# A change to a kernel

A Trainium2 kernel in raw Bass. Each change is traced through the code before it is run; then its result is given, and at the end why.

## The inputs

From the reference program:

~~~python
D_MODEL = 1024
BATCH = 1
SEQ = 1024
DEPTH = 1
CHUNK = 64
Q_BLOCK = 128
SGU_CHUNK = 128
HEAD_DIM = 64
D_ATTN = D_MODEL // 2
N_ATTN_HEADS = D_ATTN // HEAD_DIM
D_SGU = D_MODEL // 2
SGU_GROUP_DIM = 64
N_SGU_GROUPS = D_SGU // SGU_GROUP_DIM
D_MIX = D_ATTN + D_SGU
D_IN = 3 * D_ATTN + N_ATTN_HEADS + 2 * D_SGU
D_FF = -(-8 * D_MODEL // (3 * 256)) * 256
EPS = 1e-6
CTX_LEN = 256
GRID_W = 64
N_HEADS = 16
N_KV_HEADS = 4
GROUP = N_HEADS // N_KV_HEADS
HEAD_DIM_2 = D_MODEL // N_HEADS
ATTN_WIDTH = N_HEADS * HEAD_DIM_2
KV_WIDTH = N_KV_HEADS * HEAD_DIM_2
WINDOW = 128
ROPE_BASE = 10000.0
CONV_WIDTH = D_MODEL
CONV_SIZE = 3
N_EXPERTS = 16
EXPERT_FF = D_MODEL
CAPACITY_FACTOR = 2
N_MOD = 6
IN_WIDTH = ATTN_WIDTH + 2 * KV_WIDTH + 3 * CONV_WIDTH + 2 * D_MODEL
NEG_INF = -1e30
_drawn_inputs = setup_inputs
def setup_inputs(seed=0):
    out = dict(first_inputs(seed))
    for name, value in second_inputs(seed + 1).items():
        if name != "x":
            out[name + "_2"] = value
    return out
def setup_inputs(seed=0):
    import zlib
    import numpy as np
    out = dict(_drawn_inputs(seed))
    spreads = {}
    factors = {'sgu_ln_g': 4.874,
     'sgu_ln_b': 8.0,
     'ctx_2': 20.699,
     'b_mod_2': 3.038,
     'norm1_g_2': 7.39,
     'attn_sink_2': 8.0,
     'norm2_g_2': 51.621,
     'final_norm_g_2': 7.518,
     'c_ctx_2': 5.181,
     'w_proj_attn_2': 3.121}
    for name, (base, spread) in spreads.items():
        noise = np.random.default_rng([zlib.crc32(name.encode()), seed]).standard_normal(out[name].shape)
        drawn = base * np.exp(spread * noise) if base else spread * noise
        out[name] = jnp.asarray(drawn.astype(out[name].dtype))
    for name, factor in factors.items():
        out[name] = (out[name] * factor).astype(out[name].dtype)
    return out
~~~

## The kernel

This version passes the check below. Parts that the changes do not touch are left out, as marked.

~~~python
from contextlib import ExitStack
import numpy as np
import concourse.bass as bass
from concourse import mybir
F32 = mybir.dt.float32
F32R = mybir.dt.float32r
U32 = mybir.dt.uint32
ALU = mybir.AluOpType
ACT = mybir.ActivationFunctionType
AX = mybir.AxisListType
KB = 256
EPS = 1e-6
# ... lines 13 to 15 left out
AR0 = 48
SHARED = {
    "pe_once": "f_acc vec_turned kc_acc ws_turned sg_acc top_turned top_reversed tn_turned pc_acc",
    "act_once": "act_in kc_out_a ws_out_a sink_exp rows_out",
    "dve_once": "setup_bs setup_vec gate gate_c kc_out_v ws_masked ws_out_v zb_clear rows_sum rows_gain "
# ... lines 21 to 27 stand in the diff
    "scaled_v": "x_scaled at_scaled_v zu_scaled_v xt1_scaled xt1_diff_v",
    "scaled_p": "at_scaled_p xt1_diff_p",
    "high": "x_high at_high zu_high xn2_high h_high md_high tn_high o2_high y_high m2_high xe_high hb_high",
    "low": "x_low at_low zu_low xn2_low h_low o2_low y_low m2_low hb_low xe_low md_low tn_low",
    "s_acc": "s1_acc s2_acc", "s_max": "s1_max s2_max", "s_exp": "s1_exp s2_exp",
    "p_turned": "p1_turned p2_turned", "p_out_a": "p1_out_a p2_out_a", "p_out_v": "p1_out_v p2_out_v",
    "o_acc": "o1_acc o2_acc", "o_out": "o1_out o2_out",
# ... lines 35 to 37 left out
    "act_route": "lt_out lg_exp act_table x3T_out_a x3_scaled rank_value last_column last_softmax xe_raw top_number top_copied",
    "dve_route": "lt_taken hx2 x3T_out_v x3_gated x3_half~ rank_column softmax_scale rank_slots rank_compared rank_own ranked",
    "load1": "x_in1 e_raw2 h_in1 q_in1", "load2": "x_in2 e_raw3 h_in2 q_in2", "load3": "x_in3 e_raw4 h_in3 q_in3", "load4": "x_in4 e_raw5 h_in4 q_in4",
    "load5": "x_in5 e_raw6 h_in5 q_in5", "load6": "x_in6 e_raw7 h_in6 q_in6", "load7": "x_in7 e_raw8 h_in7 q_in7",
    "load8": "cb_in0 e_raw9 wd_in0 xr_in0", "load9": "cb_in1 e_raw10 wd_in1 xr_in1",
    "load0": "x_in0 h_in0 q_in0", "load10": "cs_in ws_in wd_in2 k_in", "mod0": "mod_raw0 wd_in3 y_back0", "mod1": "mod_raw1 wd_in4 y_back1", "ln_dma": "ln_in wd_in5 grow_in",
    "xast0": "xa_st0 dn_add_T0 rope_st0", "xast1": "xa_st1 dn_add_Tb rope_st1", "xast2": "xa_st2 dn_add_Tc rope_st2",
    "xhst0": "xh_st0 dn_add_S0 x2n_st0", "xhst1": "xh_st1 dn_add_Sb x2n_st1", "xhst2": "xh_st2 dn_add_Sc",
    "w_raw0": "w_raw0 rest_in", "w_raw1": "w_raw1 aside1", "x_dma": "wd_in6", "y_dma": "wd_in7", "st0": "y_st0 h_st0 pc_st0", "st1": "y_st1 h_st1 pc_st1",
    "gl0": "gl0 ct_in1", "gl1": "gl1 ct_in2",
    "x_row_sums": "x1_half x2_half", "rope_step": "rope_swap rope_cos rope_sin",
}
SEM_OF = {event: sem for sem, events in SHARED.items() for event in events.split()}
class Marks:
    def __init__(self, new_sem):
        self.new_sem, self.sems, self.count, self.value = new_sem, {}, {}, {}
# ... lines 54 to 63 left out
    def then_inc(self, sem, by):
        return self
class Engine:
    def __init__(self, name, e, marks):
        self.name, self.e, self.marks, self.seen = name, e, marks, {}
        self.turn, self.freed, self.kept = 0, [None] * 8, ()
    def did(self, name, *key):
        return self._counted(name, key, 1)
    def landed(self, name, *key):
        return self._counted(name, key, 16)
# ... lines 74 to 80 left out
    def wait_ge(self, name, *key):
        m = self.marks
        if self.e is None:
            return
        value = m.value[(name, *key)] if key or name[-1] != "~" else m.counted(name)
        sem = m.sem(name)
        if self.seen.get(sem.name, 0) < value:
            self.e.wait_ge(sem, value)
            self.seen[sem.name] = value
    def bank(self, *freed_by):
        while self.turn % 8 in self.kept:
            self.turn += 1
        b = self.turn % 8
        self.turn += 1
# ... lines 95 to 116 left out
    def tensor_copy(self, o, i):
        return Unsent() if self.e is None else self.e.tensor_copy(o, i)
# ... lines 119 to 140 left out
    def dma_start(self, o, i):
        return Unsent() if self.e is None else self.e.dma_start(o, i)
# ... lines 143 to 152 left out
def cols(ap, n):
    return ap.unsqueeze(2).to_broadcast([ap.shape[0], ap.shape[1], n])
def wrows(w, c0, n, k0=0, nk=8):
    return w[k0 * 128:(k0 + nk) * 128, c0:c0 + n].rearrange("(k p) n -> p k n", p=128)
def tile128(i):
    return slice(i * 128, (i + 1) * 128)
def half512(h):
    return slice(h * 512, (h + 1) * 512)
# ... lines 161 to 166 left out
):
    ctx = ExitStack()
    with ctx:
        def sb(name, shape, dt=F32):
            return ctx.enter_context(nc.sbuf_tensor(name, shape, dt))
        def new_sem(name):
            return ctx.enter_context(nc.semaphore(name))
        x1_dram, x2_dram, xh_dram, xa_dram, y_dram, sa_dram, sc_dram = (
# ... lines 175 to 180 stand in the diff
        rows_dram = nc.dram_tensor("rows_scratch", [2, 6144], F32, kind="Internal").ap()
        mod_dram = nc.dram_tensor("mod_scratch", [2, 6144], F32, kind="Internal").ap()
        base = -(-nc.sbuf_base // 32) * 32
        sb("M", [128, int(SLAB * KB)])
# ... lines 185 to 213 left out
        WT = []
# ... lines 215 to 249 left out
        ST = [("g", 0), ("k", 0), ("g", 1), ("q", 0), ("g", 2), ("q", 1), ("g", 3), ("q", 2), ("q", 3)] + [
            p for j in range(4) for p in (("b", j), ("u", 2 * j), ("u", 2 * j + 1))] + [("g", j) for j in range(4, 8)]
        for kind, j in ST:
            if kind == "k":
                feat(w2, 1024)
            elif kind == "q":
# ... lines 256 to 259 left out
            elif kind == "b":
                feat(w2, 2560 + 256 * j)
            elif kind == "u":
# ... lines 263 to 265 left out
        W_PC = len(WT)
# ... lines 267 to 287 left out
        def w_load(sp, n):
            parts, nk, cols_, _ = WT[n]
            if n >= 2:
                sp.wait_ge("w_low", n - 2)
            for place, src in parts:
                sp.dma_start(place(w_raw(n)), src).then_inc(*sp.landed(f"w_raw{n % 2}", n))
# ... lines 294 to 351 left out
        def ps(sem, *key):
            return PS[:, bank_of.get((sem, *key), 0), :]
# ... lines 354 to 375 left out
        def sums4(dve, h0, two, ss=None, sq=None):
            ss, sq = ssum if ss is None else ss, ssq if sq is None else sq
            s4 = slice(h0, h0 + 4)
# ... lines 379 to 397 left out
        def setup_sp(sp):
            for i in range(NT):
                sp.dma_start(X[:, i, :], x[0, tile128(i), :]).then_inc(*sp.landed(f"x_in{i}", "x"))
                if i == 3:
                    w_load(sp, W_QK[0])
            w_load(sp, W_F)
# ... lines 404 to 413 left out
        def setup_act(act):
            rows = [(mix_norm_g[0], 8), (out_norm_g[0], 8), (ffn_norm_g[0], 8), (c_2[0], 8), (c_ctx_2, 8)]
            r0 = 0
            for v, n in rows:
# ... lines 418 to 549 left out
        def cb_load(sp, p):
# ... lines 551 to 554 left out
            sp.dma_start(cbp[p % 2], c_dram[2 * p:2 * p + 2, :].partition_broadcast(128)).then_inc(*sp.landed(f"cb_in{p % 2}", p))
        def in_sp(sp):
            for n in range(W_V, W_V + 2):
                w_load(sp, n)
            cb_load(sp, 0)
            cb_load(sp, 1)
            for n in range(W_QK[1], W_Z + 1):
                w_load(sp, n)
            cb_load(sp, 2)
            w_load(sp, W_Z + 1)
            cb_load(sp, 3)
            w_load(sp, W_Z + 2)
            w_load(sp, W_Z + 3)
            sp.wait_ge("o1_acc", 31)
            sp.dma_start(wsn, w_s[0].rearrange("g i j -> i g j")).then_inc(*sp.landed("ws_in"))
            sp.dma_start(lng, sgu_ln_g.partition_broadcast(128).rearrange("p a n -> p (a n)")).then_inc(*sp.landed("ln_in"))
            sp.dma_start(lnb, sgu_ln_b.partition_broadcast(128).rearrange("p a n -> p (a n)")).then_inc(*sp.landed("ln_in"))
            w_load(sp, W_O)
        def in_pe(pe):
# ... lines 574 to 580 left out
            pe.turn = 0
# ... lines 582 to 593 left out
        def in_dve(dve):
# ... lines 595 to 606 left out
            dve.tensor_tensor_scan(cTk[0:8], one[0:8].to_broadcast([8, 1024]), ctmp[0:8], 0.0, ALU.mult, ALU.add).then_inc(
# ... lines 608 to 620 left out
        rinv = sm(16)
# ... lines 622 to 639 left out
        def qk1(pe, s):
# ... lines 641 to 647 left out
            for c0 in range(0, n, 512):
                wd = min(512, n - c0)
                for a in range(2):
                    hp = slice(64 * a, 64 * a + 64)
# ... lines 652 to 654 left out
        def turn1(pe, s, c):
            p, i, n = step1(s)
            f, m = chunks1(s)[c]
            b = 4 + pe.turn % 2
            pe.turn += 1
# ... lines 660 to 680 left out
        def turn_o1(pe, g):
            b = 4 + pe.turn % 2
            pe.turn += 1
# ... lines 684 to 783 left out
        def o1_scale(dve, g):
# ... lines 785 to 787 left out
            dve.tensor_tensor(at8[:, i0:i0 + 4, tile128(g // 2)].rearrange("p i (a d) -> p i a d", d=64),
                              ps("o1_turned", g).rearrange("p (i a d) -> p i a d", a=2, d=64),
                              rinv1.rearrange("p (i a) -> p i a", a=2).unsqueeze(3).to_broadcast([128, 4, 2, 64]), ALU.mult).then_inc(
# ... lines 791 to 812 left out
        def attn1_pool(pool):
            for s in range(NS1):
# ... lines 815 to 821 left out
                pool.tensor_tensor(m, m, negm.unsqueeze(1).to_broadcast([128, 2, 128]), ALU.add).then_inc(*pool.did("cb_masked", s))
# ... lines 823 to 860 left out
        def z_pe(pe):
            pe.turn = 0
# ... lines 863 to 967 left out
        def merge_sp(sp):
            for n in range(W_O + 1, W_GU + 1):
                w_load(sp, n)
# ... lines 971 to 975 left out
        def merge_pe(pe):
# ... lines 977 to 1005 left out
            for c, kg, i in WO_ORDER:
                wo_group(c, kg, i)
                if (c, kg, i) == (1, 0, 7):
                    pe.turn, pe.kept = 0, range(4, 8)
# ... lines 1010 to 1012 left out
            pe.turn, pe.kept = 0, ()
        def merge_act(act):
# ... lines 1015 to 1026 left out
            for c in range(2):
                w_high(act, W_O + c + 2)
                for i in range(NT):
# ... lines 1030 to 1039 left out
                    if (c, i) == (1, 3):
                        root_of(act, ssum[:, 0:4], "x1", 0)
                        gu_high(act, 0, "P1")
                        gu_high(act, 0, "P2")
# ... lines 1044 to 1047 left out
        def merge_dve(dve):
# ... lines 1049 to 1067 left out
            for c in range(2):
                w_low(dve, W_O + c + 2)
                for i in range(NT):
# ... lines 1071 to 1082 left out
                    if (c, i) == (1, 3):
# ... lines 1084 to 1088 left out
                        gu_low(dve, 0, "P2")
        def merge_pool(pool):
            pool.wait_ge("zu_low", 7)
            pool.dma_start(x1, x[0].rearrange("(i p) n -> p i n", p=128)).then_inc(*pool.landed("x_again"))
            pool.dma_start(ffn_row, ffn_norm_g[0].partition_broadcast(128)).then_inc(*pool.landed("x_again"))
# ... lines 1094 to 1106 left out
        def rows_pool_in(pool):
# ... lines 1108 to 1110 left out
            pool.dma_start(modr[0:8], eighths(mod_dram[0])).then_inc(*pool.landed("rows_in"))
            pool.dma_start(modc[0:8], eighths(mod_dram[1, 0:2048])).then_inc(*pool.landed("rows_in"))
            pool.dma_start(biasr[0:8], eighths(b_mod_2[0])).then_inc(*pool.landed("rows_in"))
            pool.dma_start(n1r[0:8], norm1_g_2[0].rearrange("(r q) -> r q", q=128)).then_inc(*pool.landed("rows_in"))
            pool.dma_start(n2r[0:8], norm2_g_2[0].rearrange("(r q) -> r q", q=128)).then_inc(*pool.landed("rows_in"))
            pool.dma_start(fgr[0:8], final_norm_g.rearrange("(r q) -> r q", q=128)).then_inc(*pool.landed("rows_in"))
        def rows_dve(dve):
            dve.wait_ge("rows_in")
# ... lines 1119 to 1308 left out
        def gu_silu0(act, c):
            act.wait_ge("gu_acc", c, "P2")
            if c:
                act.wait_ge("h_out", c - 1, 0)
            act.activation(sil[0], ps("gu_acc", c, "P2"), ACT.Silu).then_inc(*act.did("gu_silu", c, 0))
# ... lines 1314 to 1362 left out
        hs = [tuple(rr(32 + 4 * j + a, 512) for a in (0, 2)) for j in range(4)]
# ... lines 1364 to 1411 left out
        def rest_load(sp):
            sp.wait_ge("gu_acc", 21, "P3")
            sp.dma_start(h_rest, h_block("A11", 8, 3).rearrange("(t p) n -> p t n", p=128)).then_inc(*sp.landed("rest_in"))
            sp.dma_start(w_rest, w_block("B22", 8, 3).rearrange("(t p) n -> p t n", p=128)).then_inc(*sp.landed("rest_in"))
# ... lines 1416 to 1458 left out
        def down_sp(sp):
# ... lines 1460 to 1467 left out
            sp.wait_ge("h_st0", 20)
            sp.wait_ge("h_st1", 21)
# ... lines 1470 to 1595 left out
        def dn_highs(act, n):
            for x, ring in (("A", hs), ("B", ws)):
# ... lines 1598 to 1601 left out
                else:
                    act.wait_ge("gu_acc", 21, "P1" if x == "A" else "P2")
# ... lines 1604 to 1620 left out
        def dn_sum(dve, S, c):
# ... lines 1622 to 1633 left out
            elif c == 2:
                v, ready = h_rest if S == "S3" else w_rest, [("rest_in",)]
# ... lines 1636 to 1660 left out
        def down_act(act):
            for n in range(4, 77):
# ... lines 1663 to 1674 left out
                if n == 36:
                    act.wait_ge("cx_in")
# ... lines 1677 to 1689 left out
        def ffn_dve(dve):
# ... lines 1691 to 1709 left out
            for P in "P2 P7 P5 P4 P3".split():
                gu_low(dve, 1, P)
            for c in range(1, 22):
                qs = mod_at(c)
                gu_u2(dve, c)
                for P in "P1 P6 P2".split():
# ... lines 1716 to 1740 left out
        def h2_sum(dve, c, i):
            dve.wait_ge("act_junk~", "x2", i, c)
            dve.wait_ge(("sqrow_b" if c else "sqrow_a"))
            dve.tensor_tensor_reduce(out=sq_buf(c, i), in0=sq_buf(c, i), in1=sqB if c else sqA, scale=1.0, scalar=0.0,
                                     op0=ALU.mult, op1=ALU.add, accum_out=ssq2[:, i, c:c + 1]).then_inc(*dve.did("h2_sum", c, i))
        def h2_mean(dve, h):
            s4 = slice(4 * h, 4 * h + 4)
# ... lines 1748 to 1758 left out
        def dn_result(dve, what):
            for i in range(4):
                if what == "C11":
                    dve.wait_ge("dn_acc", dn_step("P2", 10), i)
                    dve.wait_ge("x1_back", "first")
# ... lines 1764 to 1769 left out
                elif what == "U2_in":
                    dve.wait_ge("x2_half", "U2", i)
                    dve.wait_ge("x1_back", "second")
# ... lines 1773 to 1778 left out
                elif what == "U3_in":
                    dve.wait_ge("x2_half", "U3", i)
                    dve.wait_ge("x1_back", "last")
                    xs = x2[:, i + 4, half512(1)]
                    dve.tensor_tensor(xs, xs, dU3[:, i, :], ALU.add).then_inc(*dve.did("x2_half", "U3_in", i))
                elif what == "U3_in0":
                    dve.wait_ge("x2_half", "U3", i)
                    dve.wait_ge("x1_back", "last")
# ... lines 1787 to 1803 left out
        def down_dve(dve):
            sums = {n: what for what, n in SUM_AT.items()}
            results = {24: "C11", 46: "U2", 48: "U2_in", 57: "U3", 58: "U3_in", 59: "C22", 62: "U3_in0", 68: "C21"}
            for n in range(4, 77):
# ... lines 1808 to 1819 left out
                if n == 39:
                    inverse_of(dve, ssumc, rsc, "cx")
                    dve.wait_ge("rstd", "cx")
                    dve.wait_ge("crows_in")
# ... lines 1824 to 1846 left out
        def row_load(pool, dst, j, c, sem):
            src = rows_dram[j:j + 1, 1024 * c:1024 * c + 1024]
            pool.dma_start(dst, src.partition_broadcast(128).rearrange("p a n -> p (a n)")).then_inc(*pool.landed(sem))
        def ffn_pool(pool):
# ... lines 1851 to 1868 left out
            pool.dma_start(sqA, rows_dram[1, 2048:2560].partition_broadcast(128)).then_inc(*pool.landed("sqrow_a"))
# ... lines 1870 to 1882 left out
        def down_pool(pool):
            pool.wait_ge("h_low", 12, "B")
            pool.dma_start(x2[:, 0:4, 0:512], x1_dram[0:512, 0:512].rearrange("(i p) n -> p i n", p=128)).then_inc(
                *pool.landed("x1_back", "first"))
            pool.wait_ge("sqrow_a")
            pool.wait_ge("h_low", 18, "B")
            for dst, j, c in ((cA1row, 1, 1), (csh1row, 1, 0)):
                row_load(pool, dst, j, c, "crows_in")
            pool.wait_ge("x1_back", "first")
            pool.dma_start(cx, ctx_2[0].rearrange("(i p) n -> p i n", p=128)).then_inc(*pool.landed("cx_in"))
            for c in range(3):
                dn_add(pool, "T2", c)
            pool.wait_ge("cx_in")
            pool.dma_start(x2[:, 0:4, 512:1024], x1_dram[0:512, 512:1024].rearrange("(i p) n -> p i n", p=128)).then_inc(
                *pool.landed("x1_back", "second"))
# ... lines 1898 to 1901 left out
            pool.wait_ge("x1_back", "second")
            pool.dma_start(x2[:, 4:8, :], x1_dram[512:1024, :].rearrange("(i p) n -> p i n", p=128)).then_inc(
                *pool.landed("x1_back", "last"))
            pool.wait_ge("x2_half", "U3", 3)
            pool.dma_start(sqB, rows_dram[1, 2560:3072].partition_broadcast(128)).then_inc(*pool.landed("sqrow_b"))
            pool.wait_ge("h_low", dn_step("P4", 10), "B")
            for dst, j, c in ((A1row, 0, 1), (sh1row, 0, 0)):
                row_load(pool, dst, j, c, "xrows_in")
# ... lines 1910 to 1930 left out
        def modulate_dve(dve, i):
            dve.wait_ge("rstd", "h2", i // 4)
            dve.wait_ge("xrows_in")
# ... lines 1934 to 2038 left out
        NST = len(ST)
        LAST = NST - 1
        C_AT = {ST[c]: c for c in range(NST)}
        ST_ORDER = "P1 P6 P7 P5 P2 P4 P3".split()
        ROPE_C = [C_AT["k", 0]] + [C_AT["q", j] for j in range(4)]
        ROPE_Q = ["22", "11", "21", "12"]
        ST_B = {"P1": "B11", "P2": "B21", "P3": "B22", "P4": "T4", "P5": "T1", "P6": "T2", "P7": "T3"}
        ST_SUM = {"P6": "S2", "P7": "S3", "P5": "S1", "P3": "S4"}
        ST_PLACE = {"P1": 32, "P2": 36, "P5": 40, "P7": 16, "P6": 20, "P4": 24, "P3": 28}
# ... lines 2048 to 2062 left out
        def st_source(c, P):
# ... lines 2064 to 2066 left out
            return {"P1": v[:, 0:4, 0:128], "P2": v[:, 4:8, 0:128], "P4": v[:, 4:8, 128:256]}[P]
# ... lines 2068 to 2086 left out
        def st_high(act, c, P):
# ... lines 2088 to 2092 left out
            if c:
                act.wait_ge("st_acc", c - 1, P)
# ... lines 2095 to 2111 left out
        def st_product(pe, c, P):
            H, L = st_split(P)
            Bh, Bl = XB[ST_B[P]]
            if P == "P2":
                bank_of["st_acc", c, P] = bank_of["st_acc", c, "P1"]
                pe.wait_ge("st_s1", c)
            elif P == "P3":
                bank_of["st_acc", c, P] = bank_of["st_acc", c, "P5"]
                pe.wait_ge("st_up", c, "22")
            else:
                bank_of["st_acc", c, P] = pe.bank(*{"P1": ("st_c11", c), "P6": ("st_up", c, "U2"), "P7": ("st_up", c, "U3"),
# ... lines 2123 to 2125 left out
            for k in range(4):
                t = mm3(pe, ps("st_acc", c, P), (H[:, k, :], L[:, k, :]), (Bh[:, k, :], Bl[:, k, :]),
                        k == 0 and P not in ("P2", "P3"), k == 3, **(dict(skip_group_check=True) if P in ("P2", "P3") else {}))
            t.then_inc(*pe.did("st_acc", c, P))
        def st_dst(c, q):
            kind, j = ST[c]
            tile, half = int(q[0]) - 1, int(q[1]) - 1
            if kind in "kq":
                return ropeb[rope_of(c, q) % 2][0]
            if kind == "b":
                return bb[tile][:, half, :]
            if kind == "g":
                return gt(j, 2 * tile + half)
            return zb[:, 1 + 512 * half:513 + 512 * half] if tile else ub[half]
        def st_dst_free(e, c, q):
            kind, j = ST[c]
            tile, half = int(q[0]) - 1, int(q[1]) - 1
            if kind in "kq":
# ... lines 2144 to 2148 left out
            elif kind == "b":
# ... lines 2150 to 2154 left out
            elif kind == "g":
# ... lines 2156 to 2171 left out
        def st_first(act, c):
            act.wait_ge("st_acc", c, "P1")
# ... lines 2174 to 2177 left out
            act.activation(su2, ps("st_acc", c, "P1"), ACT.Copy).then_inc(*act.did("st_s1", c))
        def st_c11(act, c):
            act.wait_ge("st_acc", c, "P2")
            st_dst_free(act, c, "11")
            if ST[c][0] == "g":
                act.activation(st_dst(c, "11"), ps("st_acc", c, "P2"), ACT.Sigmoid).then_inc(*act.did("st_c11", c))
            else:
                act.activation(st_dst(c, "11"), ps("st_acc", c, "P2"), ACT.Copy).then_inc(*act.did("st_c11", c))
        def st_u2(dve, c):
            dve.wait_ge("st_s1", c)
            dve.wait_ge("st_acc", c, "P6")
            dve.tensor_tensor(su2, ps("st_acc", c, "P6"), su2, ALU.add).then_inc(*dve.did("st_up", c, "U2"))
        def st_u3(dve, c):
            dve.wait_ge("st_up", c, "U2")
            dve.wait_ge("st_acc", c, "P7")
            dve.tensor_tensor(su3, ps("st_acc", c, "P7"), su2, ALU.add).then_inc(*dve.did("st_up", c, "U3"))
        def st_c22(dve, c):
            dve.wait_ge("st_up", c, "U3")
            dve.wait_ge("st_acc", c, "P5")
            st_dst_free(dve, c, "22")
            dve.tensor_tensor(st_dst(c, "22"), ps("st_acc", c, "P5"), su3, ALU.add).then_inc(*dve.did("st_up", c, "22"))
        def st_c21(dve, c):
            dve.wait_ge("st_acc", c, "P4")
            st_dst_free(dve, c, "21")
            dve.tensor_tensor(st_dst(c, "21"), su3, ps("st_acc", c, "P4"), ALU.subtract).then_inc(*dve.did("st_up", c, "21"))
        def st_c12(dve, c):
            dve.wait_ge("st_acc", c, "P3")
            st_dst_free(dve, c, "12")
            dve.tensor_tensor(st_dst(c, "12"), ps("st_acc", c, "P3"), su2, ALU.add).then_inc(*dve.did("st_up", c, "12"))
# ... lines 2207 to 2268 left out
        def residual_load(sp, i):
            if i == 0:
                sp.wait_ge("o2_acc", 15)
                sp.dma_start(growb, final_norm_g.partition_broadcast(128)).then_inc(*sp.landed("grow_in"))
# ... lines 2273 to 2283 left out
        def second_sp(sp):
            w_load(sp, W_ST)
            w_load(sp, W_ST + 1)
# ... lines 2287 to 2290 left out
            for c in range(2, NST):
                w_load(sp, W_ST + c)
# ... lines 2293 to 2295 left out
            sp.wait_ge("y_st0", 6)
            sp.wait_ge("y_st1", 7)
            sp.dma_start(k2, q_dram[1024:1280, :].rearrange("(k p) n -> p k n", p=128)).then_inc(*sp.landed("k_in"))
            w_load(sp, W_PC)
            w_load(sp, W_PC + 1)
            sp.wait_ge("st_acc", LAST, "P6")
            q_load(sp, 0)
            sp.wait_ge("st_acc", LAST, "P7")
            y_load(sp, 0)
            sp.wait_ge("st_acc", LAST, "P5")
# ... lines 2306 to 2308 left out
            sp.wait_ge("st_acc", LAST, "P4")
# ... lines 2310 to 2312 left out
        def second_pe(pe):
# ... lines 2314 to 2335 left out
            pe.kept = (bank_of["st_acc", 0, "P1"], bank_of["st_acc", 0, "P5"])
            for i in range(4):
                turn_tn(pe, "T2", i)
            st_product(pe, 0, "P2")
            st_product(pe, 0, "P7")
            pe.kept = (bank_of["st_acc", 0, "P5"], bank_of["st_acc", 0, "P7"])
# ... lines 2342 to 2346 left out
            pe.turn += ST_SHIFT
# ... lines 2348 to 2350 left out
            w_done[W_PC - 2], w_done[W_PC - 1] = ("st_acc", LAST, "P7"), ("st_acc", LAST, "P2")
            pe.turn = 0
        def second_act(act):
# ... lines 2354 to 2367 left out
            st_high(act, 0, "P2")
# ... lines 2369 to 2391 left out
            for P in "P5 P2 P7 P6".split():
# ... lines 2393 to 2400 left out
            for c in range(1, NST):
                kind, j = ST[c]
                st_first(act, c)
                if c == LAST:
                    w_high(act, W_PC)
                for P in "P1 P6 P7 P5".split():
                    st_high(act, c + 1, P)
                if kind == "g":
                    gate_sigmoid(act, j, "22")
                st_c11(act, c)
                if c == LAST:
                    w_high(act, W_PC + 1)
                st_high(act, c + 1, "P2")
                st_high(act, c + 1, "P4")
                if kind == "g":
                    gate_sigmoid(act, j, "21")
                if c == LAST:
                    for k in range(4):
                        y_high(act, 0, k)
                if kind == "g":
# ... lines 2421 to 2423 left out
        def second_dve(dve):
# ... lines 2425 to 2457 left out
            st_low(dve, 0, "P2")
# ... lines 2459 to 2477 left out
            for P in "P5 P2 P7 P6".split():
# ... lines 2479 to 2482 left out
            for c in range(1, NST):
                kind, j = ST[c]
# ... lines 2485 to 2506 left out
                if c == LAST:
                    w_low(dve, W_PC)
# ... lines 2509 to 2512 left out
                st_low(dve, c + 1, "P2")
                if c == LAST:
                    w_low(dve, W_PC + 1)
# ... lines 2516 to 2518 left out
                if c == LAST:
# ... lines 2520 to 2522 left out
        def second_pool(pool):
            pool.dma_start(sinkr, attn_sink_2[0].rearrange("a b -> (a b)").partition_broadcast(128)).then_inc(*pool.landed("sink_in"))
# ... lines 2525 to 2536 left out
            for c in range(NST):
                kind, j = ST[c]
# ... lines 2539 to 2545 left out
                if kind == "u":
                    zb_gate(pool, j, 0)
                    zb_gate(pool, j, 1)
                if kind == "g":
                    gate_store(pool, j, *((0, 0) if c == 0 else (1, 1)))
                    gate_store(pool, j, *((1, 1) if c == 0 else (0, 0)))
                    if c == LAST:
# ... lines 2553 to 2555 left out
        amask, amask0, rspread = ar(48, 640), ar(50.5, 512), ar(52.5, 4, 128)
# ... lines 2557 to 2574 left out
        def y_load(sp, h):
            if h == 0:
                sp.wait_ge("y_st1", 7)
# ... lines 2578 to 2580 left out
        def y_high(act, h, k):
            act.wait_ge(f"y_back{h}")
            n = 8 * h + k
            if n < 4:
                act.wait_ge("w_low", W_ST + LAST)
            elif n < 12:
                act.wait_ge("st_acc", LAST, "P3")
# ... lines 2588 to 2612 left out
        def gs_load(sp, n):
            if n >= 16:
                return
            if n >= 2:
                sp.wait_ge("pc_out", n - 2)
            else:
                sp.wait_ge("st_acc", LAST, "P2")
# ... lines 2620 to 2633 stand in the diff
            o = 640 * (2 * a + s % 2)
            return PS[:, 0:5, :].rearrange("p b n -> p (b n)")[:, o + lo:o + hi]
        def qk2(pe, s):
            i, pr, j, heads = step2(s)
# ... lines 2638 to 2641 left out
            for x, (a, b, lo, hi) in enumerate(QK_PIECES):
                hi = min(hi, n)
                if lo < hi:
                    hp = slice(64 * a, 64 * a + 64)
# ... lines 2646 to 2652 left out
        def turn_bank(pe):
            pe.turn += 1
            return 5 if pe.turn % 2 else 7
# ... lines 2656 to 2670 left out
        def values2(pe, g):
# ... lines 2672 to 2677 left out
            for n, j in enumerate(ks):
                for a in range(2):
                    vs = slice((2 * pr + a) * 64, (2 * pr + a + 1) * 64)
                    val = vc[:, int(j[1]), vs] if isinstance(j, str) else v2[:, j, vs]
                    rows = PT2[a][:, n, :] if n < 4 else PT5[:, a, :]
                    t = pe.matmul(PS[64 * a:64 * a + 64, 7, :], val, rows, n == 0, n == len(ks) - 1, skip_group_check=True)
            t.then_inc(*pe.did("o2_acc", g))
        def sums2(pe, g):
            b = turn_bank(pe)
            pe.take(b, "o2_out", g)
            bank_of["o2_sums", g] = b
            pe.wait_ge("o2_spread", g)
            for j in range(4):
                t = pe.transpose(PS[:, b, tile128(j)], rspread[:, j, :], ident)
            t.then_inc(*pe.did("o2_sums", g))
        def fill_part(pe, p, k1):
            n, k = p // 4, 2 * (p % 4) + k1
            w, h = W_PC + n // 2, n % 2
# ... lines 2696 to 2704 left out
        def mix_pe(pe):
# ... lines 2706 to 2712 left out
                for k1 in range(2):
                    fill_part(pe, s, k1)
            for s in range(0, NS2, 2):
                if s + 2 < NS2:
# ... lines 2717 to 2724 stand in the diff
                        if s:
                            fill_part(pe, s_, c)
                if len(chunks2(s)) == 3:
# ... lines 2728 to 2735 stand in the diff
            pe.turn = 0
        def p2_evacuate(e, s, c):
            if c not in chunks2(s) or p2_out(s, c)[1] != s or p2_out(s, c)[0] != {"ACT": "p2_out_a", "DVE": "p2_out_v"}[e.name]:
                return
            e.wait_ge("p2_turned", s, c)
            if s == 0 and c == 1:
                e.wait_ge("y_st0", 6)
# ... lines 2743 to 2758 left out
        def sink_exp(act, g):
            hs = slice(8 * (g % 2), 8 * (g % 2) + 8)
            act.wait_ge("sink_arg", g)
            act.activation(esk[:, hs], esk[:, hs], ACT.Exp).then_inc(*act.did("sink_exp", g))
        def o2_take(act, g):
            act.wait_ge("o2_acc", g)
            if g >= 2:
                act.wait_ge("o2_out", g - 2)
            act.activation(on[g % 2], PS[:, 7, :], ACT.Copy).then_inc(*act.did("o2_taken", g))
        def mix_act(act):
# ... lines 2769 to 2773 left out
            for s in range(0, NS2, 2):
                if s >= 12 and s % 8 == 4:
                    w_high(act, W_PC + s // 8 + 1)
# ... lines 2777 to 2809 left out
        def sink_arg(dve, g):
            i, hs = g // 2, slice(8 * (g % 2), 8 * (g % 2) + 8)
            dve.wait_ge("s2_max", 4 * g + 3, 1)
            dve.tensor_tensor(esk[:, hs], sinkr[:, hs], nms[:, i % 2, hs], ALU.add).then_inc(*dve.did("sink_arg", g))
        def row_sums2(dve, g):
            i, hs = g // 2, slice(8 * (g % 2), 8 * (g % 2) + 8)
            dve.wait_ge("s2_exp", 4 * g + 3, 1)
            dve.wait_ge("sink_exp", g)
            dve.tensor_tensor(rinv[:, hs], esk[:, hs], rsum[:, i % 2, hs], ALU.add).then_inc(*dve.did("dve_order~"))
            dve.wait_ge("dve_order~")
# ... lines 2820 to 2828 stand in the diff
            if n >= 2:
                dve.wait_ge(f"pc_st{n % 2}", n - 2)
            dve.tensor_tensor(pcb[n % 2], PS[:, 6, :], gs[n % 2], ALU.mult).then_inc(*dve.did("pc_out", n))
        def mix_dve(dve):
            dve.wait_ge("amask")
# ... lines 2834 to 2842 left out
            for s in range(0, NS2, 2):
                g, late = s // 4, s and s % 4 == 0
                if s >= 12 and s % 8 == 4:
                    w_low(dve, W_PC + s // 8 + 1)
# ... lines 2847 to 2866 left out
        def mix_masks(pool):
            pool.wait_ge("st_acc", LAST, "P2")
# ... lines 2869 to 2875 left out
            pool.affine_select(out=amask0[:, 384:512], in_=amask0[:, 384:512], compare_op=ALU.is_ge, fill=NEG, base=0,
                               pattern=[[-1, 128]], channel_multiplier=1).then_inc(*pool.did("amask", 2))
        def mix_pool(pool):
            for s in range(NS2):
# ... lines 2880 to 2895 stand in the diff
        M_ = ar(0, 8, 1024)
        gl = [ar(68 + 2 * n, 512) for n in range(4)]
        g1row, g2row = ar(64, 1024), ar(84, 1024)
        A2row, sh2row = ar(76, 1024), ar(80, 1024)
        oh, ol = rr(88, 8, 1024), rr(120, 8, 1024)
        m2h, m2l = rr(32, 8, 1024), rr(0, 8, 1024)
        def gate_load(sp, n):
            if n >= 16:
                return
            if n < 2:
                sp.wait_ge("pc_acc", 15)
                sp.wait_ge("pc_st0")
                sp.wait_ge("pc_st1")
# ... lines 2909 to 2913 left out
        def proj_sp(sp):
            w_load(sp, W_PA + 1)
            w_load(sp, W_PA + 2)
            for n in range(2):
                gate_load(sp, n)
            for n in range(16):
                if n % 2 == 0 and n <= 10:
                    w_load(sp, W_PA + n // 2 + 3)
# ... lines 2922 to 2933 left out
        def o2_round(act, h, k):
            act.wait_ge("o2_out", 8 * h + 6 + k // 4)
# ... lines 2936 to 2951 left out
        def proj_dve(dve):
            for h in range(2):
                if h:
                    w_low(dve, W_PA + 1)
                for k in range(8):
# ... lines 2957 to 2961 left out
                    if h == 0 and k == 5:
                        dve.wait_ge("pc_st0")
                        dve.wait_ge("pc_st1")
# ... lines 2965 to 2984 left out
        def proj_pool(pool):
            pool.wait_ge("o2_sums", 15)
            pool.wait_ge("rows_st")
            for dst, c in ((g1row, 2), (g2row, 5), (A2row, 4), (sh2row, 3)):
                src = rows_dram[0:1, 1024 * c:1024 * c + 1024]
                pool.dma_start(dst, src.partition_broadcast(128).rearrange("p a n -> p (a n)")).then_inc(*pool.landed("grows_in"))
            pool.wait_ge("o2_out", 14)
# ... lines 2992 to 3010 left out
        ROUTE = [("out", 0, 0, 0, 4), ("out", 1, 0, 0, 4), ("out", 2, 0, 0, 4), ("out", 0, 0, 4, 8), ("out", 1, 0, 4, 8),
                 ("out", 2, 0, 4, 8), ("shift",), ("out", 0, 1, 0, 8), ("norm", 0),
                 ("out", 1, 1, 0, 8), ("turn", 0, 0), ("turn", 0, 4), ("norm", 1),
                 ("out", 2, 1, 0, 8), ("route", 0, 0, 8), ("turn", 1, 0), ("turn", 1, 4), ("norm", 2),
                 ("out", 3, 0, 0, 8), ("pick", 0), ("choose", 0), ("route", 1, 0, 8), ("turn", 2, 0), ("turn", 2, 4),
                 ("out", 3, 1, 0, 8), ("row", 0), ("rank", 0), ("pick", 1), ("choose", 1), ("route", 2, 0, 8), ("norm", 3),
                 ("out", 4, 0, 0, 8), ("row", 1), ("rank", 1), ("pick", 2), ("choose", 2), ("turn", 3, 0), ("turn", 3, 4),
                 ("out", 4, 1, 0, 8), ("tally", 1), ("row", 2), ("rank", 2), ("route", 3, 0, 8), ("norm", 4),
                 ("out", 5, 0, 0, 8), ("tally", 2), ("pick", 3), ("choose", 3), ("turn", 4, 0), ("turn", 4, 4),
                 ("out", 5, 1, 0, 8), ("row", 3), ("rank", 3), ("route", 4, 0, 8), ("norm", 5),
                 ("out", 6, 0, 0, 8), ("tally", 3), ("pick", 4), ("choose", 4), ("turn", 5, 0), ("turn", 5, 4),
                 ("out", 6, 1, 0, 8), ("row", 4), ("rank", 4), ("route", 5, 0, 8), ("norm", 6), ("pair", 0),
                 ("out", 7, 0, 0, 8), ("pick", 5), ("turn", 6, 0), ("turn", 6, 4), ("choose", 5), ("tally", 4),
                 ("out", 7, 1, 0, 4), ("route", 6, 0, 8), ("turn", 7, 0), ("row", 5), ("rank", 5), ("out", 7, 1, 4, 5),
                 ("pick", 6), ("choose", 6), ("out", 7, 1, 5, 8), ("tally", 5), ("row", 6), ("pair", 1), ("pair", 2),
                 ("route", 7, 0, 4), ("turn", 7, 4), ("norm", 7), ("rank", 6), ("route", 7, 4, 8), ("pick", 7), ("choose", 7),
# ... lines 3027 to 3047 left out
        def rank_count(dve, i):
            n = 128 * (i + 1)
            own = slice(n - 128, n)
# ... lines 3051 to 3056 left out
            dve.scalar_tensor_tensor(compared[:, 0:n], ranked[:, 0:n], first_column(i), one.to_broadcast([128, n]), ALU.is_ge,
# ... lines 3058 to 3086 left out
        def out2_sp(sp):
            for n in range(W_O2 + 1, W_END):
                w_load(sp, n)
# ... lines 3090 to 3102 left out
        def out2_pe(pe):
            pe.turn = 0
# ... lines 3105 to 3113 left out
            for what, *part in ROUTE:
# ... lines 3115 to 3125 left out
                elif what == "turn":
# ... lines 3127 to 3129 left out
                elif what == "route":
# ... lines 3131 to 3137 left out
                    for k in range(k0, k1):
                        part4 = slice(32 * (k % 4), 32 * (k % 4) + 32)
# ... lines 3140 to 3169 left out
        def out2_act(act):
# ... lines 3171 to 3173 left out
            for what, *part in ROUTE:
# ... lines 3175 to 3188 left out
                elif what == "turn" and part[0] == 4:
# ... lines 3190 to 3198 left out
                elif what == "choose":
                    act.wait_ge("lg_shifted", i)
                    act.activation(aff_of(i), aff_of(i), ACT.Exp, accum_out=e3[:, i:i + 1]).then_inc(*act.did("lg_exp", i))
                    if i == 7:
                        act.wait_ge("softmax_scale")
                        act.wait_ge("row_turned", 6)
                        act.activation(column, first_column(7).to_broadcast([128, 128]), ACT.Copy, scale=e3[:, 7:8]).then_inc(
# ... lines 3206 to 3214 left out
        def out2_dve(dve):
# ... lines 3216 to 3226 left out
            for what, *part in ROUTE:
# ... lines 3228 to 3256 left out
                elif what == "turn" and part[0] == 0:
# ... lines 3258 to 3265 left out
                elif what == "choose":
# ... lines 3267 to 3284 left out
                    dve.tensor_copy(column, first_column(i).to_broadcast([128, 128])).then_inc(*dve.did("rank_column", i))
# ... lines 3286 to 3340 left out
        e_names = ["w_raw0", "w_raw1"] + [f"e_raw{j}" for j in range(2, NR)]
# ... lines 3342 to 3430 left out
        def top8(rows, r_):
            return rows[0:32, 8 * r_:8 * r_ + 8]
# ... lines 3433 to 3504 left out
        LAST_PART = [slice(0, 512), slice(512, 768), slice(768, 1024)]
# ... lines 3506 to 3775 left out
        rows, ssr, rsr = xg, sm(3), sm(1)
        def final_sp(sp):
            sp.wait_ge("hx2_last")
            sp.dma_start(fg, final_norm_g_2.partition_broadcast(128)).then_inc(*sp.landed("fg_in"))
# ... lines 3780 to 3793 left out
        def final_act(act):
# ... lines 3795 to 3798 left out
            for c in range(3):
                act.wait_ge("row_sum", c)
                square(act, rows[:, LAST_PART[c]], ssr[:, c:c + 1], "r", c, junk=row_junk[:, LAST_PART[c]])
# ... lines 3802 to 3804 left out
            act.activation(rows[:, 0:512], rows[:, 0:512], ACT.Copy, scale=rsr[:, 0:1]).then_inc(*act.did("rows_out"))
        def last_rows(dve, c):
# ... lines 3807 to 3812 left out
            dve.wait_ge("xg_in", "rows")
            dve.tensor_tensor(rows[:, cs], rows[:, cs], yt[:, cs], ALU.add).then_inc(*dve.did("row_sum", c))
# ... lines 3815 to 3830 left out
        def final_dve(dve):
# ... lines 3832 to 3840 left out
            dve.tensor_tensor(rows[:, 0:512], rows[:, 0:512], fg[:, 0:512], ALU.mult).then_inc(*dve.did("row_sum", "gain"))
# ... lines 3842 to 3844 left out
            dve.scalar_tensor_tensor(rows[:, 512:1024], rows[:, 512:1024], rsr, fg[:, 512:1024], ALU.mult, ALU.mult).then_inc(
                *dve.did("y_out_f", "rows"))
        def final_pool(pool):
            pool.wait_ge("xe_turned", 15, 4)
            pool.wait_ge("sc_st", 14)
            pool.indirect_dma_start(rows, None, xa_dram,
                                    bass.IndirectOffsetOnAxis(ap=idxT[:, 15:16].bitcast(U32), axis=0)).then_inc(
                *pool.landed("xg_in", "rows"))
            pool.wait_ge("out_st")
            pool.wait_ge("rows_out")
            pool.wait_ge("y_out_f", "rows")
            pool.indirect_dma_start(out[0], bass.IndirectOffsetOnAxis(ap=idxT[:, 15:16].bitcast(U32), axis=0),
                                    rows, None).then_inc(*pool.landed("sc_st", "out"))
# ... lines 3858 to 3983 left out
~~~

## The check

Each version is built for the chip and then run in the instruction-level simulator with its race detector on. The run must end, and the outputs must be finite and agree with the reference within bounds. A version can fail by a data race, a semaphore race, a deadlock, NaN or inf, wrong values, a read of memory that it has not written, or a refusal by the build. The simulator fills memory that was never written with NaN and refuses most reads of bytes that still belong to an earlier tile.

## Change 1, to the kernel above

~~~diff
--- before.py
+++ after.py
@@ -21,7 +21,7 @@
                 "st_sum_v softmax lg_raw lg_shifted lc_out wr_gain sh2_spread a2_cols top top_idf top_taken chosen idx_out "
                 "cx_scaled cx_shifted xt2_scaled x2_last",
     "pool_once": "xt2 gu_sum h_out hx2_last st_sum zmul tn_diff_p y_low_p",
-    "rows_dma": "rows_in xrows_in", "grow_dma": "sqrow_a crows_in", "sqrow_dma": "sqrow_b", "x1_dma": "x1_back cx_in",
+    "rows_dma": "rows_in xrows_in rs_in", "grow_dma": "sqrow_a crows_in", "sqrow_dma": "sqrow_b rs_st", "x1_dma": "x1_back cx_in",
     "mod_st00": "mod_st00 x2s0", "mod_st01": "mod_st01 x2s1", "mod_st10": "mod_st10 x2s2", "mod_st11": "mod_st11 x2s3",
     "g_st0": "x1s4 x2s4 g_st0", "g_st1": "x1s5 x2s5 g_st1", "g_st2": "x1s6 x2s6 g_st2", "g_st3": "x1s7 x2s7 g_st3",
     "scaled_a": "at_scaled_a zu_scaled_a",
@@ -175,6 +175,7 @@
             nc.dram_tensor(f"{n}_scratch", [1024, 1024], F32, kind="Internal").ap()
             for n in ("x1", "x2", "xh", "xa", "y", "sa", "sc"))
         pc_dram = nc.dram_tensor("pc_scratch", [1024, 1024], F32, kind="Internal").ap()
+        rs_dram = nc.dram_tensor("rs_scratch", [8, 128], F32, kind="Internal").ap()
         q_dram = nc.dram_tensor("q_scratch", [1280, 1024], F32, kind="Internal").ap()
         c_dram = nc.dram_tensor("c_scratch", [8, 1024], F32, kind="Internal").ap()
         h_dram = nc.dram_tensor("h_scratch", [2816, 1024], F32, kind="Internal").ap()
@@ -2620,14 +2621,37 @@
                 for x in range(4):
                     sp.wait_ge(f"g_st{x}", 7)
             sp.dma_start(gs[n % 2], sc_dram[tile128(n // 2), half512(n % 2)]).then_inc(*sp.landed(f"gl{n % 2}", "c", n))
+        def spread_store(sp, g):
+            if g > 14:
+                return
+            sp.wait_ge("o2_rinv", g)
+            if g:
+                sp.wait_ge("rs_in", g - 1, 1)
+            else:
+                sp.wait_ge("sqrow_b")
+            sp.dma_start(rs_dram.rearrange("r q -> q r"), rinv[:, 8 * (g % 2):8 * (g % 2) + 8]).then_inc(*sp.landed("rs_st", g))
+        def spread_load(sp, g):
+            if g > 14:
+                return
+            sp.wait_ge("rs_st", g)
+            if g:
+                sp.wait_ge("o2_out", g - 1)
+            else:
+                sp.wait_ge("st_acc", LAST, "P2")
+            for a in range(2):
+                sp.dma_start(rspread[64 * a:64 * a + 64].rearrange("p j n -> p (j n)"),
+                             rs_dram[4 * a:4 * a + 4].rearrange("r q -> (r q)").partition_broadcast(64)).then_inc(
+                    *sp.landed("rs_in", g, a))
         def mix_sp(sp):
             gs_load(sp, 0)
             gs_load(sp, 1)
             for j in range(8):
-                gs_load(sp, 2 * j + 2)
-                if j < 7:
-                    w_load(sp, W_PC + j + 2)
-                gs_load(sp, 2 * j + 3)
+                for g in (2 * j, 2 * j + 1):
+                    spread_store(sp, g)
+                    gs_load(sp, g + 2)
+                    spread_load(sp, g)
+                    if g % 2 == 0 and j < 7:
+                        w_load(sp, W_PC + j + 2)
         QK_PIECES = ((0, 1, 384, 640), (1, 0, 256, 640), (0, 0, 0, 256), (1, 1, 256, 640), (0, 0, 256, 512), (0, 0, 512, 640),
                      (1, 0, 0, 256), (0, 1, 0, 256), (1, 1, 0, 128), (0, 1, 256, 384), (1, 1, 128, 256))
         def scores2(s, a, lo, hi):
@@ -2717,8 +2741,7 @@
                     qk2(pe, s + 2)
                 if s and s % 4 == 0:
                     values2(pe, s // 4 - 1)
-                if s % 4 == 0:
-                    pe.turn = 0
+                pe.turn = 0
                 for s_ in (s, s + 1):
                     for c in range(2):
                         turn2(pe, s_, c)
@@ -2728,8 +2751,6 @@
                     turn_fifth(pe, s)
                 pe.named("p2_turned", s)
                 pe.named("p2_turned", s + 1)
-                if s and s % 4 == 0:
-                    sums2(pe, s // 4 - 1)
             values2(pe, 15)
             pe.turn = 0
             sums2(pe, 15)
@@ -2820,9 +2841,14 @@
             dve.reciprocal(rinv[:, hs], rinv[:, hs]).then_inc(*dve.did("o2_rinv", g))
         def o2_normed(dve, g):
             dve.wait_ge("o2_taken", g)
-            dve.wait_ge("o2_sums", g)
+            if g < 15:
+                dve.wait_ge("rs_in", g, 1)
+                inverses = rspread
+            else:
+                dve.wait_ge("o2_sums", g)
+                inverses = ps("o2_sums", g).rearrange("p (k n) -> p k n", n=128)
             dve.tensor_tensor(q2_of(g // 2)[:, 4 * (g % 2):4 * (g % 2) + 4, :], on[g % 2].rearrange("p (k n) -> p k n", n=128),
-                              ps("o2_sums", g).rearrange("p (k n) -> p k n", n=128), ALU.mult).then_inc(*dve.did("o2_out", g))
+                              inverses, ALU.mult).then_inc(*dve.did("o2_out", g))
         def pc_take(dve, n):
             dve.wait_ge("pc_acc", n)
             dve.wait_ge(f"gl{n % 2}", "c", n)
@@ -2880,16 +2906,14 @@
                 for h, k in y_parts(s):
                     if h:
                         y_low(pool, h, k)
+                if s == 63:
+                    pool.wait_ge("o2_rinv", 15)
+                    pool.wait_ge("o2_out", 14)
+                    pool.tensor_copy(rspread.rearrange("p j (a d) -> p j a d", d=64),
+                                     rinv[:, 8:16].rearrange("p (a j) -> p j a", j=4).unsqueeze(3).to_broadcast(
+                                         [128, 4, 2, 64])).then_inc(*pool.did("o2_spread", 15))
                 if s % 4 == 3:
-                    g = s // 4
-                    hs = slice(8 * (g % 2), 8 * (g % 2) + 8)
-                    pool.wait_ge("o2_rinv", g)
-                    if g:
-                        pool.wait_ge("o2_sums", g - 1)
-                    pool.tensor_copy(rspread.rearrange("p j (a d) -> p j a d", d=64),
-                                     rinv[:, hs].rearrange("p (a j) -> p j a", j=4).unsqueeze(3).to_broadcast(
-                                         [128, 4, 2, 64])).then_inc(*pool.did("o2_spread", g))
-                    pc_store(pool, g)
+                    pc_store(pool, s // 4)
         def pc_store(pool, n):
             pool.wait_ge("pc_out", n)
             pool.dma_start(pc_dram[tile128(n // 2), half512(n % 2)], pcb[n % 2]).then_inc(*pool.landed(f"pc_st{n % 2}", n))
~~~

### Trace

1. Hunks in order.
 - SHARED: `rs_in` joins semaphore `rows_dma` (`rows_in xrows_in`); `rs_st` joins `sqrow_dma` (`sqrow_b`).
 - New DRAM `rs_dram` [8,128] F32.
 - SP: `spread_store`/`spread_load` for g 0..14; `mix_sp` reordered (store, `gs_load(g+2)`, load, `w_load` on even g).
 - PE: `pe.turn = 0` at every pair; `sums2` dropped for g 0..14, kept for 15. Banks 5 and 7.
 - DVE `o2_normed`: in1 is `rspread` for g<15, PSUM for 15.
 - Pool: the `rspread` fill stays only at s=63 (g=15); `pc_store(s//4)` remains.

2. Are the values the same? Old fill: `rspread[q, j, 64a+d] = rinv[q, 8*(g%2)+4a+j]`. The transpose gave PSUM[64a+d, 128j+q] = that value. New: `rs_dram[r, q] = rinv[q, 8*(g%2)+r]`, then partitions 64a..64a+63 receive rows 4a..4a+3 flattened, so `rspread[64a+d, j, q] = rinv[q, 8*(g%2)+4a+j]`. Equal for a=0, j=3 (row 3) and a=1, j=0 (row 4). The shape [128,4,128] matches `on` rearranged "p k n".

3. Shapes and operands. The store is [128,8] SBUF to a [128,8] view of DRAM with steps [1, 128]: 1024 four-byte runs. The Trainium skill's DMA page calls a strided last dim one descriptor per element; 128 partitions over 16 engines gives 64 plus 1 per engine, far under 65,535. The load is [64,512] from a 1-D `partition_broadcast`, the same form as `ffn_norm_g[0].partition_broadcast(128)`. A source may repeat. The DVE operands `on` and `rspread` are both SBUF from partition 0, so no quadrant split. Whether the builder objects to a strided last dim is not shown by any printed line.

4. DRAM `rs_dram` ordering. Is the read after the write? `sp.wait_ge("rs_st", g)` precedes both loads, with the full completion count. Is the next write after both reads? `sp.wait_ge("rs_in", g - 1, 1)` has a value that counts a=0 as well as a=1, since both increment one semaphore. g=0: first write. g=7: waits `rs_in` 6. g=14: waits 13. Closed.

5. `rspread` ordering. Load g overwrites what `o2_normed(g-1)` read: `sp.wait_ge("o2_out", g - 1)`. For g=0 the tenant before is at issue. SP has passed `o2_rinv` 0, which needs `s2_exp` 3, which needs PE scores issued after all `st_product` work; `gs_load` adds the `g_st` 7 waits. The old pool write hung on the same `o2_rinv` 0. At s=63 the pool waits `o2_out` 14, so the last SBUF reader is done, and that reader had waited for `rs_in` 14. PE `sums2(15)` waits `o2_spread` 15. Every trip is covered.

6. `rinv` overwrite: `row_sums2(g+2)` writes the half that store g reads. Formerly the guard was `o2_normed(g)` waiting on `o2_sums` g, behind the pool copy. Now `o2_normed(g)` waits `rs_in` g, behind `rs_st` g. It sits at the same DVE position, so whatever order held before holds now; the `mix_dve` body is left out.

7. Semaphore sharing. Could an `rs_st` increment satisfy a `sqrow_b` wait early? `spread_store(0)` waits `sqrow_b` first. For `rows_dma`, DVE `modulate_dve` waits `xrows_in`, and the `o2_rinv` 0 that SP waits for comes later on DVE. Two `rs_in` DMAs in flight are waited on by their sum, and load g+1 is not issued until `rs_in` g is complete. Counting values across Pool and SP depends on the order of the dry pass, which is left out; phase by phase it is consistent.

8. PE banks. `turn_bank` gives 5 for odd, 7 for even. With a fifth turn a pair uses 5,7,5,7,5; the next pair now starts on 5 again. Is that new? The old code already had it from s%4==2 (no `sums2`) to the next s%4==0, which reset to 0. Reuse waits for whatever `take` recorded; the turn bodies are left out. At s%4==0 `values2` uses 7 and the first turn 5, unchanged. `bank_of["o2_sums", g]` is read only for g=15, where `pe.turn = 0` then `sums2` yields bank 5 as before.

9. Deadlock: SP blocks in order, so load g sits behind `gs_load(g+2)`, which waits `pc_out` g. Could DVE run `o2_normed(g)` before `pc_take(g)`? Part n fills p=4n..4n+3 into bank 6, read by `PS[:, 6, :]`. In pair 4n+4 PE starts part n+1 in that bank, which must wait for `pc_out` n; the old `sums2(n)` came at that pair's end. So in the passing program `pc_take(n)` already preceded `o2_normed(n)` on DVE. No cycle there.

10. `pc_take(m+2)` needs `gs_load(m+2)`, behind store m: `o2_rinv` m and `rs_in` m-1, the latter behind `o2_out` m-2. The old pool did spread m (waiting `o2_rinv` m and `o2_sums` m-1), then `pc_store(m)`, and `pc_take(m+2)` waits `pc_st` m; so `o2_rinv` m came before it. `o2_out` m-2 freed the bank of `sums2(m-2)`, which the next pair's turns reuse ahead of `sums2(m-1)`; so it too came before. No cycle.

11. `w_load(W_PC+j+2)` is now after load 2j. It is needed at s=8j+12 (`W_PC + s//8 + 1`). Its predecessors are `o2_rinv` 2j, `pc_out` 2j and `o2_out` 2j-1, around pairs 8j+2 to 8j+4. j=0: needed at s=12, ready near 4. j=6: needed at 60, ready near 52. Its own wait, `w_low` W_PC+j, falls at s=8j-4 or earlier. Open slack everywhere.

12. Removed waits. `o2_normed` writes `q2_of(g//2)` half g%2; formerly behind `o2_sums` g. Now `o2_taken` g implies `values2(g)`, in PE order after this group's `qk2` steps 4g..4g+3. The read of that half is finished. The pool, no longer throttled by `o2_sums`, still waits `pc_out` per group; `y_low` waits are left out. `proj_pool` waits `o2_sums` 15, still produced. At s=63 the pool waits `o2_out` 14 while DVE needs only `pc_st` 13 for `pc_take(15)`, already issued at s=55.

13. Weighing: no fault follows from the printed lines. The riskiest new access is the DMA write into `rspread`, closed by `sp.wait_ge("o2_out", g - 1)` and, for its readers, `dve.wait_ge("rs_in", g, 1)`. Remaining doubt lies in the strided store at build time and the unseen `mix_dve` order. The forecast is a pass.

Verdict before the run: it passes the check (chance of passing: 77 in 100).

### Result

The version was refused by the build.

~~~text
ValueError: Your last dimension for rs_scratch ap.ap=[[1, 128], [128, 8]] isn't contiguous! This results in O(n) DMAs for 1 element each. Fix or silence with `dma_start(..., allow_slow_non_contiguous=True)` or `with nc.allow_non_contiguous_dma(reason=...)`, which add [1, 1] padding
  line 3889, in run_sp: mix_sp(sp)
  line 2650, in mix_sp: spread_store(sp, g)
  line 2632, in spread_store: sp.dma_start(rs_dram.rearrange("r q -> q r"), rinv[:, 8 * (g % 2):8 * (g % 2) + 8]).then_inc(*sp.landed("rs_st", g))
  line 142, in dma_start: return Unsent() if self.e is None else self.e.dma_start(o, i)
~~~

## Trying a fix

Step 3 of the trace met this access and left its legality at the builder open. The message's `[[1, 128], [128, 8]]` is `rs_dram.rearrange("r q -> q r")`: last step 128, count 8, one element per run. A repair must turn `rinv` on chip; PE can, into idle `rspread`.

~~~diff
--- before.py
+++ after.py
@@ -20,5 +20,5 @@
     "dve_once": "setup_bs setup_vec gate gate_c kc_out_v ws_masked ws_out_v zb_clear rows_sum rows_gain "
                 "st_sum_v softmax lg_raw lg_shifted lc_out wr_gain sh2_spread a2_cols top top_idf top_taken chosen idx_out "
-                "cx_scaled cx_shifted xt2_scaled x2_last",
+                "cx_scaled cx_shifted xt2_scaled x2_last rs_rows",
     "pool_once": "xt2 gu_sum h_out hx2_last st_sum zmul tn_diff_p y_low_p",
     "rows_dma": "rows_in xrows_in rs_in", "grow_dma": "sqrow_a crows_in", "sqrow_dma": "sqrow_b rs_st", "x1_dma": "x1_back cx_in",
@@ -2625,10 +2625,10 @@
             if g > 14:
                 return
-            sp.wait_ge("o2_rinv", g)
+            sp.wait_ge("rs_rows", g)
             if g:
                 sp.wait_ge("rs_in", g - 1, 1)
             else:
                 sp.wait_ge("sqrow_b")
-            sp.dma_start(rs_dram.rearrange("r q -> q r"), rinv[:, 8 * (g % 2):8 * (g % 2) + 8]).then_inc(*sp.landed("rs_st", g))
+            sp.dma_start(rs_dram, rspread[0:8, 0, :]).then_inc(*sp.landed("rs_st", g))
         def spread_load(sp, g):
             if g > 14:
@@ -2707,4 +2707,10 @@
                     t = pe.matmul(PS[64 * a:64 * a + 64, 7, :], val, rows, n == 0, n == len(ks) - 1, skip_group_check=True)
             t.then_inc(*pe.did("o2_acc", g))
+        def turn_rows2(pe, g):
+            b = turn_bank(pe)
+            pe.take(b, "rs_rows", g)
+            bank_of["o2_sums", g] = b
+            pe.wait_ge("o2_rinv", g)
+            pe.transpose(PS[0:8, b, 0:128], rinv[:, 8 * (g % 2):8 * (g % 2) + 8], ident).then_inc(*pe.did("o2_sums", g))
         def sums2(pe, g):
             b = turn_bank(pe)
@@ -2742,5 +2748,6 @@
                 if s and s % 4 == 0:
                     values2(pe, s // 4 - 1)
-                pe.turn = 0
+                if s % 4 == 0:
+                    pe.turn = 0
                 for s_ in (s, s + 1):
                     for c in range(2):
@@ -2752,4 +2759,6 @@
                 pe.named("p2_turned", s)
                 pe.named("p2_turned", s + 1)
+                if s and s % 4 == 0:
+                    turn_rows2(pe, s // 4 - 1)
             values2(pe, 15)
             pe.turn = 0
@@ -2843,4 +2852,8 @@
             dve.wait_ge("o2_taken", g)
             if g < 15:
+                dve.wait_ge("o2_sums", g)
+                if g:
+                    dve.wait_ge("o2_out", g - 1)
+                dve.tensor_copy(rspread[0:8, 0, :], ps("o2_sums", g)[0:8, 0:128]).then_inc(*dve.did("rs_rows", g))
                 dve.wait_ge("rs_in", g, 1)
                 inverses = rspread
~~~

One transpose gives eight rows of 128; DVE copies them into `rspread[0:8, 0, :]`, and the store then has contiguous runs on both sides. The loads overwrite those rows only after `rs_st`. The old turn reset and transpose position return, so the bank order is the one that passed. New risks are the DVE wait for SP inside `o2_normed`, the left-out body of `take`, and the earlier tenant of `rspread` at group 0. They look moderate. Chance of passing: 72 in 100.

The patched version deadlocked.

~~~text
DeadlockException: Deadlock detected!
simulate(): machine quiescent with 14 timeline(s) still parked — deadlock:
  Core 0: DVE waits for PL, PL waits for DVE.
  Core 0: DVE is stuck at I-8172 (TensorTensor, kernel.py:108): s_rows_dma (Sem203) is 96 and must be >= 576. PL I-2066 (DMACopy, kernel.py:142) would add 16, but comes 32 instructions after I-2009, where PL is stuck; 31 more instructions would add to it.
  Core 0: PL is stuck at I-2009 (EventSemaphore, just before kernel.py:108): s_gu_up (Sem162) is 100 and must be >= 104. DVE I-8183 (TensorTensor, k
~~~

### A second try, on top of the first

The strided store is gone; a fault in change 1 that the refusal hid now shows. The cut message has DVE needing 576 on `s_rows_dma` at 96. Six `rows_in` DMAs make 96; fifteen groups of two `rs_in` DMAs make 480; 96 + 480 = 576. So SP's `rs_in` was likely counted first, engine by engine, although `rows_in` runs earlier. DVE waits for loads that come after its own softmax work, and Pool waits for DVE. Step 7 had left this open. The line that added `rs_in` to `rows_dma` set it off. `rs_st` beside Pool's `sqrow_b` has the same slip: 15 × 16 = 240 is added to that wait, which `spread_store(0)` meets first. SP events need semaphores of SP alone; `wd_in6` and `wd_in7` are likely loaded by SP, have ended by then, and share with nothing printed later.

~~~diff
--- before.py
+++ after.py
@@ -22,5 +22,5 @@
                 "cx_scaled cx_shifted xt2_scaled x2_last rs_rows",
     "pool_once": "xt2 gu_sum h_out hx2_last st_sum zmul tn_diff_p y_low_p",
-    "rows_dma": "rows_in xrows_in rs_in", "grow_dma": "sqrow_a crows_in", "sqrow_dma": "sqrow_b rs_st", "x1_dma": "x1_back cx_in",
+    "rows_dma": "rows_in xrows_in", "grow_dma": "sqrow_a crows_in", "sqrow_dma": "sqrow_b", "x1_dma": "x1_back cx_in",
     "mod_st00": "mod_st00 x2s0", "mod_st01": "mod_st01 x2s1", "mod_st10": "mod_st10 x2s2", "mod_st11": "mod_st11 x2s3",
     "g_st0": "x1s4 x2s4 g_st0", "g_st1": "x1s5 x2s5 g_st1", "g_st2": "x1s6 x2s6 g_st2", "g_st3": "x1s7 x2s7 g_st3",
@@ -44,5 +44,5 @@
     "xast0": "xa_st0 dn_add_T0 rope_st0", "xast1": "xa_st1 dn_add_Tb rope_st1", "xast2": "xa_st2 dn_add_Tc rope_st2",
     "xhst0": "xh_st0 dn_add_S0 x2n_st0", "xhst1": "xh_st1 dn_add_Sb x2n_st1", "xhst2": "xh_st2 dn_add_Sc",
-    "w_raw0": "w_raw0 rest_in", "w_raw1": "w_raw1 aside1", "x_dma": "wd_in6", "y_dma": "wd_in7", "st0": "y_st0 h_st0 pc_st0", "st1": "y_st1 h_st1 pc_st1",
+    "w_raw0": "w_raw0 rest_in", "w_raw1": "w_raw1 aside1", "x_dma": "wd_in6 rs_in", "y_dma": "wd_in7 rs_st", "st0": "y_st0 h_st0 pc_st0", "st1": "y_st1 h_st1 pc_st1",
     "gl0": "gl0 ct_in1", "gl1": "gl1 ct_in2",
     "x_row_sums": "x1_half x2_half", "rope_step": "rope_swap rope_cos rope_sin",
~~~

Both Pool semaphores return to the counts that passed, and the two new events follow `wd_in6` and `wd_in7` in SP's own order, so counted and real order agree. No semaphore is added. What remains is the attention phase, which no run has reached: the transpose, the DVE copy, the bank freed by `rs_rows`, and the DVE wait for `rs_in`. A left-out user of `x_dma` or `y_dma` is a smaller risk. A pass is more likely than not. Chance of passing: 70 in 100.

The patched version passed the check.

The patched version passed, not run on a chip; the patch cures both faults. Each of groups 0 to 14 keeps one PE transpose and adds a DVE copy and a DVE wait for the DMAs inside `o2_normed`. The restored turn reset was not tested alone. "which `spread_store(0)` meets first" is false: `h2_sum` waits on `sqrow_b` earlier. "A repair must turn `rinv` on chip" is too strong: the message also offers `allow_slow_non_contiguous=True`, which would keep the slow store. The SP-only use of `x_dma` and `y_dma` was a guess at left-out lines; the `sqrow_b` wait left in `spread_store` is unneeded.

## Why change 1 failed

In this raw Bass kernel the builder refuses a DMA access pattern whose last dimension is not contiguous unless it is explicitly allowed. The rule comes from the message; the Trainium skill's DMA page gives the cost, one descriptor per element, and advises a contiguous last dimension. Before the change no DMA turned the inverses: PE transposed them, and DVE read them from PSUM.

The refusal hid a second fault. A semaphore shared by several events holds one running count, so an awaited value must count only increments that can arrive before the wait has to pass, and no uncounted increment may stand in for a counted one. The awaited 576 is what results when all thirty `rs_in` increments are counted ahead of the six of `rows_in`; that the count is taken engine by engine is inferred, since the counting lines are left out. Events that SP performs late had raised the value awaited for Pool's earlier loads. Those loads alone could not reach it, and the engines waited for each other in a circle. Before the change `rows_dma` and `sqrow_dma` carried only Pool's loads, in Pool's own program order, and both orders agreed.

On a chip. The build refuses this version, so no program exists and nothing reaches a chip.

The trace in hindsight. Step 3 had the exact place and the right numbers, then left the builder's view as "not shown by any printed line". Step 13 listed it as a doubt and still forecast a pass. The printed code gave a contrast that was not drawn: the other rearranged DMAs keep a contiguous axis last, as in `"(k p) n -> p k n"`, `"(i p) n -> p i n"` and `w_s[0].rearrange("g i j -> i g j")`. The new store puts a strided axis innermost, with no allowance around it.

Step 7 went wrong on the sharing. It asked whether an increment could satisfy a wait too early, and not whether a late event could be counted into an earlier wait. It named the dry pass as the unknown, then called the counts "phase by phase" consistent; the first try's run shows that they were not. The wait on `sqrow_b` in `spread_store` orders the run and cannot change how values are counted.

Step 5 supports the first load through a chain of inferred waits, though `spread_load` itself prints `sp.wait_ge("st_acc", LAST, "P2")` for g = 0. The run of the patched version reports no race or deadlock in the attention phase, but it tests that order with the transpose and the copy added, not the order of the failing version.

To carry over. When a change to a raw Bass kernel adds a DMA through a rearranged or strided view, write out its [step, count] pairs: if the last step is above 1, with a count above 1, and nothing such as `nc.allow_non_contiguous_dma` surrounds the call, expect this builder to refuse it. When a change puts an event on a shared semaphore, check for each wait which increments its value counts: none of them may itself need that wait to pass first. An increment that the value does not count must be ordered after the wait, or after the increments that the value counts. This matters above all where two engines issue the events.
